# A change to a kernel

A Trainium2 kernel in raw Bass. Each change is traced through the code before it is run; then its result is given, and at the end why.

## The inputs

From the reference program:

~~~python
D_MODEL = 1024
BATCH = 1
SEQ = 512
DEPTH = 1
DEC_BATCH = 8
DEC_SEQ = 8
PAST_LEN = 2048
PAGE_SIZE = 128
HEAD_DIM = 64
D_ATTN = D_MODEL // 2
N_HEADS = D_ATTN // HEAD_DIM
N_KV_HEADS = N_HEADS // 4
GQA_GROUP = N_HEADS // N_KV_HEADS
KV_DIM = N_KV_HEADS * HEAD_DIM
N_BRANCH = 3
CMP_LEN = 32
CMP_STRIDE = 16
CMP_HIDDEN = HEAD_DIM
SEL_BLOCK = 64
N_SEL = 16
WINDOW = 512
ROT_DIM = HEAD_DIM // 4
ROPE_THETA = 500000.0
D_CONV = D_MODEL - D_ATTN
CONV_W = 3
D_MIX = D_ATTN + D_CONV
D_FF = ((8 * D_MODEL + 3 * 256 - 1) // (3 * 256)) * 256
N_IN = D_ATTN + 2 * N_BRANCH * KV_DIM + N_BRANCH * N_HEADS + 3 * D_CONV
Q_BLOCK = 64
EPS = 1e-6
NEG_INF = -1e30
SEL_BONUS = 1e3
kernel_name = 'hymba_nsa_shortconv_adaln_step'
~~~

The reference program's inputs, by name, type and shape:

~~~text
x_prompt: float32 [1, 512, 1024]
x_sample: float32 [8, 8, 1024]
cache_k_cmp: float32 [1, 160, 128, 2, 64]
cache_v_cmp: float32 [1, 160, 128, 2, 64]
cache_k_slc: float32 [1, 160, 128, 2, 64]
cache_v_slc: float32 [1, 160, 128, 2, 64]
state_k_win: float32 [1, 8, 512, 2, 64]
state_v_win: float32 [1, 8, 512, 2, 64]
state_conv: float32 [1, 8, 2, 512]
page_table: int32 [8, 16]
c_prompt: float32 [1, 1024]
c_sample: float32 [8, 1024]
w_ada: float32 [1, 1024, 6144]
b_ada: float32 [1, 6144]
ln1_g: float32 [1, 1024]
w_in: float32 [1, 1024, 2840]
q_norm_g: float32 [1, 64]
k_norm_g: float32 [1, 3, 64]
pe_cmp: float32 [1, 32, 64]
w_ck1: float32 [1, 2048, 64]
w_ck2: float32 [1, 64, 64]
w_cv1: float32 [1, 2048, 64]
w_cv2: float32 [1, 64, 64]
w_conv: float32 [1, 3, 512]
attn_out_g: float32 [1, 512]
conv_out_g: float32 [1, 512]
w_o: float32 [1, 1024, 1024]
ln2_g: float32 [1, 1024]
w_gu: float32 [1, 1024, 5632]
w_down: float32 [1, 2816, 1024]
~~~

## The kernel

This version passes the check below. Parts that the changes do not touch are left out, as marked.

~~~python
from contextlib import ExitStack
import concourse.bass as bass
import numpy as np
from concourse import mybir
ALU = mybir.AluOpType
ACT = mybir.ActivationFunctionType
AX = mybir.AxisListType.X
F32 = mybir.dt.float32
F32R = mybir.dt.float32r
I32 = mybir.dt.int32
U32 = mybir.dt.uint32
D = 1024
# ... lines 13 to 43 left out
FAST = [(f, m) for f in range(1, 4) for m in (1, 2)] + [(f, m) for f in range(1, 4) for m in (5, 6, 7, 4, 3)]
FAST += [(f, m) for f in range(4, NFT) for m in (1, 2, 5, 6, 7, 4, 3)]
NFAST = len(FAST)
PARTS = [(0, 1), (0, 2), (0, 0), (0, 3)] + FAST
AT = {x: q for q, x in enumerate(PARTS)}
NSLOT = len(PARTS)
MADE = {x: i + 1 for i, x in enumerate([(1, 7)] + [x for x in FAST if x[1] in (4, 5, 6, 7) and x != (1, 7)])}
# ... lines 51 to 53 left out
SEG_LOW = [(0, 4), (0, 5), (0, 8), (1, 4), (1, 8), (2, 8), (2, 4), (1, 5), (2, 5), (0, 7), (1, 7), (2, 7), (0, 6), (1, 6), (2, 6),
# ... lines 55 to 105 left out
def plan_banks():
# ... lines 107 to 183 left out
    before = len(ring)
# ... lines 185 to 191 left out
    keys = [("gu",) + x for x in FAST]
# ... lines 193 to 206 left out
def plan_weights():
# ... lines 208 to 212 left out
    c += [(("gu", f, 0), None) for f in range(NFT)]
    c += [(("dn", n, kc), None) for n in range(2) for kc in DN_KC[n]]
    return c
def decoder_kernel(nc, a, o):
# ... lines 217 to 219 left out
    with ExitStack() as ctx:
# ... lines 221 to 273 left out
        mem = sb("mem", 4 * TOK + 2048 + 7168)
# ... lines 275 to 376 left out
        x1_out, x1_first_out, x1_back, slot_high, slot_low, made, seg_sum, seg_mid, seg_last, seg_high, seg_low, first_silu, second_silu, t_made, c22_made, gu_done = (
            sem(n) for n in ("x1_out", "x1_first_out", "x1_back", "slot_high", "slot_low", "made", "seg_sum", "seg_mid", "seg_last", "seg_high", "seg_low",
# ... lines 379 to 407 left out
        def loads_of(i):
            key = chunks[i][0]
            return 32 if key[0] == "gu" or key[:2] == ("ada", 2) or (key[0] == "wo" and key[2] == 0) else 16
        def weights(pe, key):
            i = chunk_of[key]
            pe.wait_ge(w_loaded[i % WR], sum(loads_of(j) for j in range(i % WR, i + 1, WR)))
            return wch[:, i % WR]
# ... lines 415 to 428 left out
        def low(eng, dst, src, hi):
            return eng.tensor_tensor(dst, src, hi.bitcast(F32), ALU.subtract)
        def job1_read(eng, j):
# ... lines 432 to 434 left out
            elif x:
# ... lines 436 to 453 left out
        def reads_job(j):
            if j < NFT:
                return lambda eng: want_filled(eng, ("gu",) + FAST[-1])
# ... lines 457 to 474 left out
        def block_of(f, m):
            z = wch[:, chunk_of["gu", f, 0] % WR].rearrange("p k n -> p (k n)").rearrange("p (k x c) -> p k x c", k=8, x=2)
            kh, x = {1: (0, 0), 2: (1, 0), 3: (1, 1), 0: (0, 1)}[m]
            return z[:, 4 * kh:4 * kh + 4, x]
        def slot(q):
            return [z[q % 8].rearrange("p (k c) -> p k c", k=4) for z in (ring_raw, ring_hi, ring_lo)]
        def slot_raw(q):
            if q >= NSLOT:
                return wch[:, chunk_of["dn", 0, 0] % WR, q - NSLOT].rearrange("p (k c) -> p k c", k=4)
            f, m = PARTS[q]
            return block_of(f, m) if m < 4 else slot(q)[0]
        def want_slot(eng, q):
            if q >= 12:
                want_filled(eng, ("gu",) + PARTS[q - 8])
            elif q >= 8:
                want_filled(eng, ("gp", q // 2 - 2))
            elif q >= 5:
                want_filled(eng, ("wo", 1, 4))
# ... lines 493 to 529 left out
        def _(sp):
# ... lines 531 to 533 left out
            def load(i):
                if i >= WR:
# ... lines 536 to 538 left out
                    elif kind == "cv":
                        sp.wait_ge(lo1_ready, 6 + 2 * n + 2)
                    elif kind == "gu":
                        sp.wait_ge(slot_low, AT[n, 3] + 1)
                        if n:
                            sp.wait_ge(made, MADE[n, 4])
                    elif kind == "dn" and (n, kh) == (0, 0):
                        sp.wait_ge(slot_low, NSLOT + 4)
                    elif kind == "dn":
                        sp.wait_ge(lo_ready, 6 * n + DN_KC[n].index(kh))
                    elif kind == "pc":
                        want_filled(sp, ("xt", 16 + n, 3))
                    elif kind == "ada":
# ... lines 552 to 572 left out
                if kind == "gu":
# ... lines 574 to 663 left out
            g0, d0 = chunk_of["gu", 0, 0], chunk_of["dn", 0, 0]
# ... lines 665 to 684 left out
            want_filled(sp, ("gu",) + FAST[-1])
# ... lines 686 to 697 left out
        def _(pool):
# ... lines 699 to 722 left out
                    hidden_load(1)
                    for x, w in enumerate(("w_ck2", "w_cv2")):
                        pool.dma_start(w2[:, 64 * x:64 * x + 64], a[w][0]).then_inc(comp_w_loaded, 16)
                pool.indirect_dma_start(cring[:, slot_of(i), :], None, a[name].rearrange("l n (c s) k d -> (l n c) (s k d)", s=16),
                                        bass.IndirectOffsetOnAxis(idx[:, b:b + 1], 0)).then_inc(cache_loaded[slot_of(i)], 16)
                if i == 15:
                    constants_load()
            def page(i, name, b, h):
                pool.indirect_dma_start(cring[:, slot_of(i), 1024 * h:1024 * h + 1024], None,
                                        a[name].rearrange("l n (c h s) k d -> (l n c h) (s k d)", h=2, s=8),
                                        bass.IndirectOffsetOnAxis(idh[:, 8 * h + b:8 * h + b + 1], 0)
                                        ).then_inc((cache_loaded, cache_rest_loaded)[h][slot_of(i)], 16)
            pool.wait_ge(halves_ready, 1)
            for b in range(2):
                want_filled(pool, caches[12 + b][2])
            want_filled(pool, ("cv", 2, 1, 1))
            for gp in range(4):
                for h in range(2):
                    for b in range(2):
                        if gp:
                            want_filled(pool, ("T", gp - 1, 2 * h + 1, b))
                        page(16 + 4 * gp + b, "cache_k_slc", 2 * gp + b, h)
                if gp == 0:
                    want_filled(pool, ("cv", 2, 3, 1))
                window(gp, 0)
                if gp == 0:
                    for b in range(2):
                        want_filled(pool, caches[14 + b][2])
                else:
                    want_filled(pool, ("O", gp - 1, 0))
                for h in range(2):
                    for b in range(2):
                        page(18 + 4 * gp + b, "cache_v_slc", 2 * gp + b, h)
                window(gp, 1)
            def gates_load(l):
                for y in range(2):
                    at0, cols = (2 * l + y) * 32 * 512, slice(512 * y, 512 * y + 512)
                    pool.dma_start(gbc[:, 0, cols], bass.AP(g_rows.tensor, at0, [[0, 128], [1, 512]])).then_inc(gates_in, 16)
                    pool.dma_start(gbc[0:TS, 1, cols], bass.AP(g_rows.tensor, at0 + 512, [[512, NB], [0, NQ], [1, 512]])
                                   ).then_inc(gates_in, 16)
            want_emptied(pool, ("ada", 2))
            pool.dma_start(g_rows, arows[:, 1024:1536]).then_inc(gates_out, 16)
            for s in range(NST):
                t, br, gs = STEPS[s]
                pool.wait_ge(p_recip, s + 1)
                for k in range(NKV):
                    for j, g in enumerate(gs):
                        c, h, z = column(s, k, j), G * k + g, probs(s, k, j)
                        pool.tensor_scalar(z, z, pinv[:, c:c + 1], gate[:, t, h, 1 + br:2 + br], ALU.mult, ALU.mult).then_inc(p_scaled, 1)
                if s == GATES:
                    want_filled(pool, ("pS", GATES, 0))
                    pool.wait_ge(gates_out, 16)
                    gates_load(0)
            def sums(s):
                seg, a11, a12, a21, a22 = segment(s)
                for h in range(2):
                    want_emptied(pool, ("hT", SEGS[s][0], h))
                pool.tensor_tensor(s_raw[5][:, :, seg], a21, a22, ALU.add).then_inc(seg_sum, 1)
                pool.tensor_tensor(s_raw[7][:, :, seg], a11, a21, ALU.subtract).then_inc(seg_sum, 1)
                pool.wait_ge(seg_sum, 4 * s + 2)
                pool.tensor_tensor(s_raw[6][:, :, seg], a22, s_raw[7][:, :, seg], ALU.subtract).then_inc(seg_sum, 1)
                pool.wait_ge(seg_sum, 4 * s + 3)
                pool.tensor_tensor(a12, a12, s_raw[6][:, :, seg], ALU.subtract).then_inc(seg_sum, 1)
            def make(f, m):
                weights(pool, ("gu", f, 0))
                want_slot(pool, AT[f, m])
                dst = slot(AT[f, m])[0]
                if m == 5:
                    ins = pool.tensor_tensor(dst, block_of(f, 0), block_of(f, 1), ALU.subtract)
                elif m == 6:
                    pool.wait_ge(made, MADE[f, 5])
                    ins = pool.tensor_tensor(dst, block_of(f, 3), slot(AT[f, 5])[0], ALU.subtract)
                elif m == 7:
                    ins = pool.tensor_tensor(dst, block_of(f, 3), block_of(f, 0), ALU.subtract)
                else:
                    pool.wait_ge(made, MADE[f, 6])
                    ins = pool.tensor_tensor(dst, slot(AT[f, 6])[0], block_of(f, 2), ALU.subtract)
                ins.then_inc(made, 1)
            for t in range(3):
                pool.wait_ge(h_high, t + 1)
# ... lines 803 to 810 stand in the diff
                    want_emptied(pool, ("gu", f, 6))
                    if f > 1:
                        pool.wait_ge(gu_done, 2 * f - 2)
                    pool.tensor_tensor(t_sum, m1s[f % 3], m5s[f % 2], ALU.add).then_inc(t_made, 1)
                if m == 7:
# ... lines 816 to 822 stand in the diff
            for k in range(2):
                ins = copy(xcmp[u % 2 + (0 if u < 16 else 2)][64 * (i % 2):64 * (i % 2) + 64, 4 * (i // 2):4 * (i // 2) + 4, k, 0:n],
                           ps(key)[64 * k:64 * k + 64, :].rearrange("p (j c) -> p j c", j=4)[:, :, 0:n])
            frees(ins, key)
        @block.scalar
        def _(act):
            steps = [0]
            def link(ins):
                steps[0] += 1
                ins.then_inc(act_step, 1)
                act.wait_ge(act_step, steps[0])
            act.dma_start(cst[:, 0:C_ROPE], a["consts"][:, 0:C_ROPE]).then_inc(ident_loaded, 16)
            r0 = 0
            for name, n in (("ln1_g", 8), ("ln2_g", 8), ("attn_out_g", 4), ("conv_out_g", 4)):
                dst, src = rowb[r0:r0 + n, :], a[name].rearrange("l (k p) -> (l k) p", p=128)
                if name == "attn_out_g":
                    dst = dst.rearrange("g (k d) -> g k d", k=NKV)
                    src = a[name].rearrange("l (k g d) -> (l g) k d", k=NKV, g=G)
                act.dma_start(dst, src).then_inc(gains_loaded, 16)
                r0 += n
            act.dma_start(rowb[24:36, :], a["w_conv"].rearrange("l w (k p) -> (l w k) p", p=128)).then_inc(gains_loaded, 16)
            act.dma_start(rowb[36:52, :], a["pe_cmp"].rearrange("l (k s) d -> (l k) (s d)", s=2)).then_inc(gains_loaded, 16)
            act.dma_start(stc, a["state_conv"].rearrange("l b r f -> (l b r) f")).then_inc(conv_state_loaded, 16)
            act.wait_ge(c_loaded, 32)
            act.activation(scrow, crow, ACT.Silu).then_inc(scrow_ready, 1)
            act.wait_ge(cleared, 1)
            def spread(u):
                for i in (0, 2):
                    if 2 <= u < 16:
                        want_filled(act, ("pre", u - 2))
                    want_filled(act, ("xt", u, i))
                    spread_chunks(act.copy, u, i, CH if u < 16 else PCH)
            def second_chunks(u):
                n, m = (CH, NC) if u < 16 else (PCH, PNC)
                want_filled(act, ("pre", u))
                if u:
                    act.wait_ge(silu_ready, u)
                act.copy(half[:, :, 0:m], ps(("pre", u))[64:128, 0:2 * n].rearrange("p (k c) -> p k c", k=2)[:, :, 1:n]
                         ).then_inc(half_ready, 1)
            def hidden(u):
                m, x = (NC if u < 16 else PNC), u % 2
                want_emptied(act, ("pre", u))
                if u:
                    want_filled(act, ("cmp", u - 1))
                act.activation(slu[:, :, 0:m], half[:, :, 0:m], ACT.Silu, bias=pebt[:, x:x + 1]).then_inc(silu_ready, 1)
            def first_hidden(k):
                act.wait_ge(h1_mod, min(k + 1, 4))
                high(act.copy, h1hi[k][:, 0:TOK], hT[:, k]).then_inc(h1_hi, 1)
            def high_job1(j):
                if j >= 2:
                    job1_read(act, j - 2)
                for key, raw, hi, lo in job1_parts(j):
                    weights(act, key)
                    ins = high(act.copy, hi, raw)
                ins.then_inc(hi1_ready, 1)
            def nrm(group):
                act.wait_ge(nrm_square, NORM_GROUP[group][-1] + 1)
                c0, c1 = norm_cols(group)
                act.activation(hrt[:, c0:c1], hss[:, c0:c1], ACT.Sqrt, bias=epst[:, 0:1], scale=1.0 / HD
                               ).then_inc(nrm_root, 1)
            def sample_tail(n):
                w = min(512, TEND - 512 * n)
                want_filled(act, ("in", n, 4))
                if n:
                    want_emptied(act, ("in", n - 1, 4))
                act.copy(in_tail[:, 0:w], ps(("in", n, 4))[TS:2 * TS, 0:w]).then_inc(in_tail_ready, 1)
            spread(0)
            for u in range(16):
                if u < 15:
                    spread(u + 1)
                if 2 <= u <= 6:
                    t = u - 2
                    act.wait_ge(x_loaded[t], 16)
                    if t:
                        act.wait_ge(x_square, t)
                    act.activation(hbuf[0:TM[t], 0:D], xs[0:TM[t], t, :], ACT.Square, accum_out=small[0:TM[t], t:t + 1]
                                   ).then_inc(x_square, 1)
                if u == 6:
                    act.wait_ge(x_square, 5)
                    act.activation(small[:, 8:13], small[:, 0:5], ACT.Sqrt, bias=epst[:, 0:1], scale=1.0 / D).then_inc(x_root, 1)
# ... lines 903 to 992 left out
            def key_part(gp, c):
# ... lines 994 to 996 left out
                elif gp:
# ... lines 998 to 1043 left out
                    want_filled(act, ("PT", gp, i))
                    dst = pTw if i == 4 else pT[:, 4 * i:4 * i + 4, :]
                    frees(act.copy(dst, ps(("PT", gp, i))[:, :].rearrange("p (s n) -> p s n", s=4)), ("PT", gp, i))
                if more:
                    key_part(gp + 1, 0)
                    key_part(gp + 1, 1)
                    cmp_rows(gp + 1)
            cmp_prob(0)
            def out_square(t):
                want_filled(act, ("pO", t))
                act.activation(sqo, ps(("pO", t))[:, :], ACT.Square).then_inc(a_square, 1)
            for s in range(NST + LAG):
                if s in OUT_COPY:
                    t = OUT_COPY[s]
                    want_filled(act, ("ss", t))
                    frees(act.copy(ssr[:, 128 * t:128 * t + 128], ps(("ss", t))[:, 0:128]), ("ss", t))
                if s in CMP_TURN:
                    t = CMP_TURN[s]
                    for hh in range(2):
                        want_filled(act, ("pcPT", t, hh))
                        frees(act.copy(ppTc[:, 4 * hh:4 * hh + 4, :],
                                       ps(("pcPT", t, hh))[0:PNC, :].rearrange("p (h n) -> p h n", h=4)), ("pcPT", t, hh))
                if s in Q_TURN:
                    queries_high(Q_TURN[s])
                if s < NST:
                    for k in range(NKV):
                        want_emptied(act, ("pS", s, k))
                        for j in range(len(STEPS[s][2])):
                            z, c = probs(s, k, j), column(s, k, j)
                            act.activation(z, z, ACT.Exp, bias=pmin[:, c:c + 1], scale=-1.0, accum_out=psum[:, c:c + 1]).then_inc(p_soft, 1)
                if s >= LAG:
                    v = s - LAG
                    n = len(STEPS[v][2]) * (STEPS[v][0] + 1)
                    for k in range(NKV):
                        key = ("pPT", v, k)
                        want_filled(act, key)
                        frees(act.copy(ppT[(2 * v + k) % 4][:, 0:n, :], ps(key)[:, 0:128 * n].rearrange("p (k n) -> p k n", n=128)), key)
                if s in CMP_EXP:
                    cmp_prob(CMP_EXP[s])
                if s in OUT_SQUARE:
                    out_square(OUT_SQUARE[s])
                if s == SAMPLE_SQUARE:
                    act.wait_ge(attn_ready, 1)
                    link(act.activation(sqo[0:TS, :], pj[0:TS, 4, 0:512], ACT.Square, accum_out=small[0:TS, 4:5]))
                if s == ROOT:
                    want_emptied(act, ("ss", 2))
                    act.activation(ssr[:, 0:384], ssr[:, 0:384], ACT.Sqrt, bias=epst[:, 0:1], scale=1.0 / 512)
                    act.activation(small[0:TS, 12:13], small[0:TS, 4:5], ACT.Sqrt, bias=epst[0:TS, 0:1], scale=1.0 / 512).then_inc(a_root, 1)
            out_square(3)
            want_filled(act, ("ss", 3))
            frees(act.activation(ssr[:, 384:512], ps(("ss", 3))[:, 0:128], ACT.Sqrt, bias=epst[:, 0:1], scale=1.0 / 512), ("ss", 3))
            def second_half(t):
                want_filled(act, ("hT", t, 1))
                cols = slice(128 * t, 128 * t + 128)
                for k in range(4, 8):
                    ins = act.activation(rawP[:, k, cols], ps(("hT", t, 1))[:, 128 * (k - 4):128 * (k - 3)],
                                         ACT.Identity, bias=mod[:, 1, 1, k, 0:1], scale=mod[:, 1, 0, k, 0:1])
                frees(ins, ("hT", t, 1))
                want_emptied(act, ("hT", t, 1))
                if t < 3:
                    c = early_cols(t)
                    high(act.copy, s_hi[2][:, :, c], rawP[:, 4:8, c]).then_inc(h_high, 1)
                if t > 1:
                    seg, _, _, _, a22 = segment(t - 2)
                    high(act.copy, s_hi[4][:, :, seg], a22).then_inc(seg_high, 1)
            def sums_high(s, m):
                seg = segment(s)[0]
                if m in (4, 8):
                    if s == 2:
                        act.wait_ge(last_mod, 1)
                    else:
                        want_emptied(act, ("hT", SEGS[s][0], 0))
                else:
                    act.wait_ge((seg_sum, seg_mid, seg_last)[s], 1 + (5, 7, 6, 3).index(m))
                high(act.copy, s_hi[m][:, :, seg], raw_of(s, m)).then_inc(seg_high, 1)
            def slot_cast(q):
                if q >= NSLOT:
                    weights(act, ("dn", 0, 0))
                    want_slot(act, q)
                elif PARTS[q][1] < 4:
# ... lines 1124 to 1129 stand in the diff
                reads_job(j - 2)(act)
                n, _, kc, nk = down_job(j)
                weights(act, ("dn", n, kc))
                for raw, hi, lo in job_parts(j):
                    ins = high(act.copy, hi, raw)
                ins.then_inc(hi_ready, 1)
                if j != KEPT:
                    want_done(act, 4 * kc + nk - 1)
                    for raw, hi, lo in job_acts(j):
                        ins = high(act.copy, hi[:, :, 0:TOK], raw)
                    ins.then_inc(hi_ready, 1)
            def first_acts(k0, k1):
                want_filled(act, ("gu", NFT - 1, 2))
                for k in range(k0, k1):
                    want_done(act, k)
                    raw, hi, _ = job_acts(NFT)[k]
                    high(act.copy, hi[:, :, 0:TOK], raw).then_inc(first_high, 1)
            for t in range(5):
                if t == 4:
                    second_half(3)
                if True:
                    act.wait_ge(x1_ready, 5 + t + 1)
                    if t:
                        act.wait_ge(x1_square, t)
                    if t >= 2:
                        want_filled(act, ("hT", t - 2, 1))
                    act.activation(xnb[0:TM[t], t % 2, :], xin[t][0:TM[t], :], ACT.Square, accum_out=small[0:TM[t], 16 + t:17 + t]
                                   ).then_inc(x1_square, 1)
                    act.wait_ge(x1_square, t + 1)
                    act.activation(small[0:TM[t], 24 + t:25 + t], small[0:TM[t], 16 + t:17 + t], ACT.Sqrt,
                                   bias=epst[0:TM[t], 0:1], scale=1.0 / D).then_inc(x1_root, 1)
                if 1 <= t < 4:
                    second_half(t - 1)
                if t in (1, 2):
                    slot_cast(2 * t - 2)
                    slot_cast(2 * t - 1)
                if t == 3:
                    act.wait_ge(x1_first_out, 32)
                    sums_high(0, 8)
                    slot_cast(4)
                    for m in (5, 7, 6):
                        sums_high(0, m)
            act.wait_ge(x1_inv, 1)
            act.activation(xnb[0:TS, 0, :], xin[4][0:TS, :], ACT.Copy, scale=small[0:TS, 28:29]).then_inc(x1n_ready, 1)
            def first_copy(f):
                key = ("gu", f, 1)
                want_filled(act, key)
                if f >= 3:
                    want_done(act, f - 3)
                frees(act.copy(m1s[f % 3], ps(key)[:, 0:HALF]), key)
            def plain_silu(i, dst):
                want_filled(act, ("gp", i))
                frees(act.activation(dst, ps(("gp", i))[:, 0:HALF], ACT.Silu), ("gp", i))
            slot_cast(5)
            sums_high(1, 8)
            plain_silu(0, c11s[0])
            sums_high(2, 8)
            sums_high(2, 4)
            slot_cast(6)
            first_copy(1)
            sums_high(1, 5)
            sums_high(1, 7)
            sums_high(2, 5)
            slot_cast(7)
            sums_high(1, 6)
# ... lines 1195 to 1204 stand in the diff
            first_copy(3)
            slot_cast(12)
            slot_cast(13)
            for p, (f, m) in enumerate(FAST):
                key = ("gu", f, m)
                if p < 6:
                    continue
                if m == 1:
                    first_copy(f)
                if m == 5:
                    want_filled(act, key)
                    if f >= 2:
                        want_done(act, f - 2)
                    frees(act.copy(m5s[f % 2], ps(key)[:, 0:HALF]), key)
                    want_emptied(act, ("gu", f, 2))
                    act.activation(c11s[f % 3], c11s[f % 3], ACT.Silu).then_inc(first_silu, 1)
                if m == 3:
                    want_emptied(act, ("gu", f, 4))
                    act.activation(c21, c21, ACT.Silu).then_inc(second_silu, 1)
                slot_cast(p + 8)
                if NFAST - 5 <= p < NFAST - 1:
                    first_acts(p - NFAST + 5, p - NFAST + 6)
            def down_tail(n):
                want_filled(act, ("dn", n, 4))
                if n:
                    want_emptied(act, ("dn", 0, 4))
                act.copy(dn_tail, ps(("dn", n, 4))[TS:2 * TS, :]).then_inc(dn_tail_ready, 1)
            for j in range(NFT + 1, NFT + 7):
                high_job(j)
            down_tail(0)
            for j in range(NFT + 7, NFT + 12):
                high_job(j)
            down_tail(1)
        @block.vector
        def _(dve):
            steps = [0]
            def link(ins):
                steps[0] += 1
                ins.then_inc(dve_step, 1)
                dve.wait_ge(dve_step, steps[0])
            link(dve.memset(epst[:, :], EPS))
            link(dve.memset(small[:, :], 1.0))
            link(dve.memset(hss[:, :], 1.0))
            link(dve.memset(cT[:, :], 0.0))
            dve.memset(sel32[:, :], 0.0).then_inc(cleared, 1)
            dve.wait_ge(cleared, 1)
            def evac(key, dst, src):
                want_filled(dve, key)
                frees(dve.tensor_copy(dst, src), key)
            dve.wait_ge(pages_loaded, 16)
            dve.tensor_copy(ptf.rearrange("p (n r) -> p n r", r=8), pti.unsqueeze(2).to_broadcast([NB, 16, 8])).then_inc(pages_spread, 1)
            dve.wait_ge(ident_loaded, 16)
            want_filled(dve, ("pages",))
            frees(dve.scalar_tensor_tensor(idx[:, :], ps(("pages",))[:, 0:NB], 8.0, cst[:, C_P8:C_P8 + 1].to_broadcast([128, NB]),
                                           ALU.mult, ALU.add), ("pages",))
            def x_normed(t):
                dve.tensor_scalar(xs[0:TM[t], t, :], xs[0:TM[t], t, :], small[0:TM[t], 16 + t:17 + t], None, ALU.mult
                                  ).then_inc(xn_ready, 1)
            def mod_cols(l):
                key = ("mod", l)
                want_filled(dve, key)
                v = ps(key)[:, :].rearrange("p (c x m b) -> p x m c b", c=4, x=2, m=2)
                scale, shift = (mod[:, l, x].rearrange("p (m c) b -> p m c b", m=2) for x in range(2))
                link(dve.tensor_copy(shift, v[:, 0, :, :, 0:9]))
                for m in range(2):
                    ins = dve.scalar_tensor_tensor(scale[:, m], v[:, 1, m, :, 0:9], 1.0,
                                                   colT[:, 8 * l + 4 * m:8 * l + 4 * m + 4].unsqueeze(2).to_broadcast([128, 4, 9]),
                                                   ALU.add, ALU.mult)
                frees(ins, key)
            def ada_rows(g):
                dst = arows[:, 512 * g:512 * g + 512]
                want_filled(dve, ("ada", g))
                frees(dve.tensor_tensor(dst, ps(("ada", g))[:, :], dst, ALU.add), ("ada", g))
            def low_job1(j):
                dve.wait_ge(hi1_ready, j + 1)
                for key, raw, hi, lo in job1_parts(j):
                    ins = low(dve, lo, raw, hi)
                ins.then_inc(lo1_ready, 1)
            def first_modulated():
                for t in range(5):
# ... lines 1285 to 1396 left out
            def norm_apply(i):
# ... lines 1398 to 1414 left out
                dve.tensor_tensor(x1, r[0], r[1], ALU.subtract)
# ... lines 1416 to 1488 left out
            def cmp_rank(gp):
# ... lines 1490 to 1492 left out
                link(dve.tensor_tensor(rk1.rearrange("p (j i) -> p j i", j=NC1), vi, vj, ALU.subtract))
# ... lines 1494 to 1555 left out
            def key_part(gp, c):
                if c >= 2:
                    want_filled(dve, ("S", gp, c - 2))
                elif gp:
# ... lines 1560 to 1583 left out
            def cmp_shifted():
                link(dve.tensor_reduce(small[:, 160:168], pcp, AX, ALU.max))
                dve.tensor_tensor(pcp, pcp, small[:, 160:168].unsqueeze(2).to_broadcast([128, 8, PNC]), ALU.subtract
# ... lines 1587 to 1785 left out
            def sums_low(s, m):
                seg = segment(s)[0]
                if m in (7, 6):
                    dve.wait_ge((seg_sum, seg_mid, seg_last)[s], {7: 3, 6: 4}[m])
                dve.wait_ge(seg_high, SEG_HIGH.index((s, m)) + 1)
                low(dve, s_lo[m][:, :, seg], raw_of(s, m), s_hi[m][:, :, seg]).then_inc(seg_low, 1)
            def sum_made(s, m):
                seg, a11, a12, a21, a22 = segment(s)
                count = (seg_sum, seg_mid, seg_last)[s]
                if m == 5:
                    ins = dve.tensor_tensor(s_raw[5][:, :, seg], a21, a22, ALU.add)
                elif m == 7:
                    ins = dve.tensor_tensor(s_raw[7][:, :, seg], a11, a21, ALU.subtract)
                elif m == 6:
                    dve.wait_ge(count, 2)
                    ins = dve.tensor_tensor(s_raw[6][:, :, seg], a22, s_raw[7][:, :, seg], ALU.subtract)
                else:
                    dve.wait_ge(count, 3)
                    ins = dve.tensor_tensor(a12, a12, s_raw[6][:, :, seg], ALU.subtract)
                ins.then_inc(count, 1)
            def slot_rest(q):
                dve.wait_ge(slot_high, q + 1)
                if q < NSLOT and PARTS[q][1] == 5:
                    dve.wait_ge(made, MADE[PARTS[q][0], 6])
                if q < NSLOT and PARTS[q][1] == 6:
                    dve.wait_ge(made, MADE[PARTS[q][0], 4])
                low(dve, slot(q)[2], slot_raw(q), slot(q)[1]).then_inc(slot_low, 1)
            def low_job(j):
                dve.wait_ge(hi_ready, weights_high(j))
                for raw, hi, lo in job_parts(j):
                    ins = low(dve, lo, raw, hi)
                if j != KEPT:
                    dve.wait_ge(hi_ready, weights_high(j) + 1)
                    for raw, hi, lo in job_acts(j):
                        ins = low_wide(dve, raw, hi, lo)
                ins.then_inc(lo_ready, 1)
            def first_lows(k0, k1):
                for k in range(k0, k1):
                    dve.wait_ge(first_high, k + 1)
                    low_wide(dve, *job_acts(NFT)[k]).then_inc(first_low, 1)
            dve.wait_ge(stored, 16 * N_STORED)
            dve.wait_ge(kvc_stored, 32)
            dve.wait_ge(xin_loaded, 80)
            for n in range(2):
                cols = slice(512 * n, 512 * n + 512)
                for t in range(6):
                    if n and t == 5:
                        sums_low(0, 8)
                        want_emptied(dve, ("hT", 3, 1))
                        sum_made(1, 5)
                        sum_made(1, 7)
                    if n and t:
                        second_norm(t - 1)
                        if t == 4:
                            sums_low(0, 4)
                            slot_rest(4)
                            sums_low(0, 5)
                    if t < 5:
                        key, i, P = ("wo", n, t), 5 * n + t, TM[t]
                        want_filled(dve, key)
                        dve.wait_ge(gates_in, 64)
                        if i:
                            dve.wait_ge(x1_ready, i)
                        frees(dve.tensor_tensor(x1t[0:P, :], ps(key)[0:P, :], gbc[0:P, t // 4, cols], ALU.mult), key)
                        want_emptied(dve, key)
                        dve.tensor_tensor(xin[t][0:P, cols], x1t[0:P, :], xin[t][0:P, cols], ALU.add).then_inc(x1_ready, 1)
                    if n and 1 <= t < 5:
                        first_half(t - 1)
                    if n and t in (2, 3):
                        slot_rest(2 * t - 4)
                        slot_rest(2 * t - 3)
            sums_low(1, 4)
            sum_made(1, 6)
            slot_rest(5)
            key = ("hT", 4, 0)
            want_filled(dve, key)
            v = rawS.rearrange("p k (b q) -> p k b q", b=8)
            A, B = (mod[:, 1, x, :, 1:9].unsqueeze(3).to_broadcast([128, 8, 8, 8]) for x in range(2))
            frees(dve.tensor_tensor(v, ps(key)[:, :].rearrange("p (k b q) -> p k b q", k=8, b=8), A, ALU.mult), key)
            want_emptied(dve, key)
            dve.tensor_tensor(v, v, B, ALU.add).then_inc(last_mod, 1)
            dve.wait_ge(last_mod, 1)
            sums_low(1, 8)
            sums_low(2, 8)
            sums_low(2, 4)
            def plain_product(i, gated, dst):
# ... lines 1872 to 1890 stand in the diff
                want_emptied(dve, ("gu", f, 1))
                if f >= 3:
                    want_done(dve, f - 3)
                frees(dve.tensor_tensor(c11s[f % 3], ps(key)[:, 0:HALF], m1s[f % 3], ALU.add), key)
            sums_low(2, 7)
# ... lines 1896 to 1910 stand in the diff
                if p < 7:
                    continue
                if m == 2:
                    first_result(f)
                if m == 6:
                    want_filled(dve, key)
                    want_emptied(dve, ("gu", f, 2))
                    frees(dve.tensor_tensor(m1s[f % 3], ps(key)[:, 0:HALF], m1s[f % 3], ALU.add), key)
                if m == 7:
                    want_filled(dve, key)
                    want_emptied(dve, ("gu", f, 6))
                    if f > 1:
                        dve.wait_ge(gu_done, 2 * f - 2)
                    frees(dve.tensor_tensor(u3, ps(key)[:, 0:HALF], m1s[f % 3], ALU.add), key)
                if m == 4:
                    want_filled(dve, key)
                    want_emptied(dve, ("gu", f, 7))
                    frees(dve.tensor_tensor(c21, u3, ps(key)[:, 0:HALF], ALU.subtract), key)
                if m == 3:
                    want_filled(dve, key)
                    dve.wait_ge(t_made, f)
                    frees(dve.tensor_tensor(t_sum, ps(key)[:, 0:HALF], t_sum, ALU.add), key)
                slot_rest(p + 7)
                if p == 8:
                    first_result(3)
                if m == 3:
                    want_emptied(dve, key)
                    dve.wait_ge(first_silu, f)
                    if f == 3:
                        dve.wait_ge(x1_first_out, 32)
                        dve.wait_ge(x1_out, 48)
                    dve.tensor_tensor(actT[:, f, 0:HALF], c11s[f % 3], t_sum, ALU.mult).then_inc(gu_done, 1)
                    dve.wait_ge(second_silu, f)
                    dve.wait_ge(c22_made, f)
                    dve.tensor_tensor(actT[:, f, HALF:TOK], c21, m5s[f % 2], ALU.mult).then_inc(gu_done, 1)
                if NFAST - 4 <= p:
                    first_lows(p - NFAST + 4, p - NFAST + 5)
            slot_rest(NSLOT + 3)
            for j in range(NFT + 1, NFT + 7):
                low_job(j)
            dve.wait_ge(gates_back, 64)
            dve.wait_ge(x1_back, 80)
            def down_out(n, i):
                t, cols = DN_ORDER[i], slice(512 * n, 512 * n + 512)
                key, P = ("dn", n, t), TM[t]
                want_filled(dve, key)
                if t == 4:
                    dve.wait_ge(dn_tail_ready, n + 1)
                    frees(dve.tensor_tensor(dn_tail, dn_tail, ps(key)[0:P, :], ALU.add), key)
                    want_emptied(dve, key)
                    link(dve.tensor_tensor(yt[0:P, i % 2, :], dn_tail, gbc[0:P, 1, cols], ALU.mult))
                else:
                    frees(dve.tensor_tensor(yt[0:P, i % 2, :], ps(key)[0:P, :], gbc[0:P, 0, cols], ALU.mult), key)
                    want_emptied(dve, key)
                dve.tensor_tensor(xs[0:P, t, cols], yt[0:P, i % 2, :], xs[0:P, t, cols], ALU.add).then_inc(out_ready, 1)
            for i in range(3):
                down_out(0, i)
            low_job(NFT + 7)
            for i in range(3, 5):
                down_out(0, i)
            for j in range(NFT + 8, NFT + 12):
                low_job(j)
            for i in range(5):
                down_out(1, i)
        @block.tensor
        def _(pe):
            def turn(dst, src):
                P = src.shape[0]
                return pe.transpose(dst, src, ident[0:P, 0:P])
            def products(dst, pairs, first, last):
                for k, ((sh, sl), (mh, ml)) in enumerate(pairs):
                    pe.matmul(dst, sh, ml, start=first and k == 0, stop=False)
                    pe.matmul(dst, sl, mh, start=False, stop=False)
                    ins = pe.matmul(dst, sh, mh, start=False, stop=last and k == len(pairs) - 1)
                return ins
            def products_tail(dst, pairs, first, last):
                for k, (s, (mh, ml)) in enumerate(pairs):
                    pe.matmul(dst, s, ml, start=first and k == 0, stop=False)
                    ins = pe.matmul(dst, s, mh, start=False, stop=last and k == len(pairs) - 1)
                return ins
# ... lines 1991 to 1998 left out
            def ada_step(g, kk):
# ... lines 2000 to 2002 left out
                w = weights(pe, ("ada", g, kk))
# ... lines 2004 to 2032 left out
            def turn_chunks(u):
# ... lines 2034 to 2036 left out
                else:
                    xc = weights(pe, ("pc", u - 16, 0)).rearrange("p k n -> p (k n)").rearrange("p (s n) -> p s n", s=16)
# ... lines 2039 to 2443 left out
            def project_conv(n, t):
                key = ("wo", n, t)
                want_free(pe, key)
                wt = weights(pe, ("wo", n, 1))
                for kk in range(4):
                    pe.matmul(ps(key)[0:TM[t], :], vT[:, kk, 128 * t:128 * t + TM[t]], wt[:, kk, :], start=kk == 0, stop=False)
            def project_heads(n, t):
# ... lines 2451 to 2455 left out
                wt = weights(pe, ("wo", n, 0))
# ... lines 2457 to 2482 left out
            def fast_product(p):
                f, m = FAST[p]
                key = ("gu", f, m)
                if f == 1 and m > 2:
                    pe.wait_ge(seg_low, SEG_LOW.index((2, m)) + 1)
                pe.wait_ge(slot_low, AT[f, m] + 1)
                want_free(pe, key)
                _, hi, lo = slot(AT[f, m])
                fills(products(ps(key)[:, 0:HALF], [((hi[:, k], lo[:, k]), (s_hi[m][:, k], s_lo[m][:, k])) for k in range(4)],
                               True, True), key)
            def plain_step(i):
# ... lines 2494 to 2497 left out
                if i == 2:
                    pe.wait_ge(seg_low, SEG_LOW.index((2, 4)) + 1)
# ... lines 2500 to 2502 left out
                for m, q in zip(((1, 2), (8, 4))[rows], (2 * cols, 2 * cols + 1)):
                    _, hi, lo = slot(q)
# ... lines 2505 to 2529 left out
            for p in range(2, NFAST):
# ... lines 2531 to 2584 left out
    arrays, ins, outs = {}, {}, {}
# ... lines 2586 to 2589 left out
        ins[name] = nc.dram_tensor(f"in_{name}", x.shape, _mybir.dt.from_np(x.dtype), kind="ExternalInput").ap()
# ... lines 2591 to 2595 left out
~~~

## The check

Each version is built for the chip and then run in the instruction-level simulator with its race detector on. The run must end, and the outputs must be finite and agree with the reference within bounds. A version can fail by a data race, a semaphore race, a deadlock, NaN or inf, wrong values, a read of memory that it has not written, or a refusal by the build. The simulator fills memory that was never written with NaN and refuses most reads of bytes that still belong to an earlier tile.

## Change 1, to the kernel above

~~~diff
--- before.py
+++ after.py
@@ -803,8 +803,7 @@
                 c = early_cols(t)
                 low(pool, s_lo[2][:, :, c], rawP[:, 4:8, c], s_hi[2][:, :, c]).then_inc(h_low2, 1)
             sums(0)
-            for m in (7, 5, 6):
-                make(1, m)
+            pool.wait_ge(seg_low, SEG_LOW.index((2, 3)) + 1)
             for p, (f, m) in enumerate(FAST):
                 if m == 6:
                     want_emptied(pool, ("gu", f, 5))
@@ -816,7 +815,7 @@
                     want_emptied(pool, ("gu", f, 7))
                     pool.wait_ge(t_made, f)
                     pool.tensor_tensor(m5s[f % 2], u3, m5s[f % 2], ALU.add).then_inc(c22_made, 1)
-                if 0 < p < NFAST - 8 and FAST[p + 8][1] >= 4:
+                if 2 < p < NFAST - 8 and FAST[p + 8][1] >= 4:
                     make(*FAST[p + 8])
         def spread_chunks(copy, u, i, n):
             key = ("xt", u, i)
@@ -1124,6 +1123,8 @@
                     weights(act, ("gu", PARTS[q][0], 0))
                     want_slot(act, q)
                 else:
+                    if PARTS[q][0] == 1:
+                        want_slot(act, q)
                     act.wait_ge(made, MADE[PARTS[q]])
                 high(act.copy, slot(q)[1], slot_raw(q)).then_inc(slot_high, 1)
             def high_job(j):
@@ -1195,10 +1196,10 @@
             sums_high(2, 7)
             sums_high(2, 6)
             plain_silu(2, c21)
+            slot_cast(8)
+            slot_cast(9)
             for s in range(3):
                 sums_high(s, 3)
-            slot_cast(8)
-            slot_cast(9)
             first_copy(2)
             slot_cast(10)
             slot_cast(11)
@@ -1872,19 +1873,39 @@
                 want_emptied(dve, ("gp", i - 1))
                 want_filled(dve, ("gp", i))
                 frees(dve.tensor_tensor(dst, gated, ps(("gp", i))[:, 0:HALF], ALU.mult), ("gp", i))
+            def first_made(m):
+                weights(dve, ("gu", 1, 0))
+                dst = slot(AT[1, m])[0]
+                if m == 7:
+                    ins = dve.tensor_tensor(dst, block_of(1, 3), block_of(1, 0), ALU.subtract)
+                elif m == 5:
+                    ins = dve.tensor_tensor(dst, block_of(1, 0), block_of(1, 1), ALU.subtract)
+                elif m == 6:
+                    dve.wait_ge(made, MADE[1, 5])
+                    ins = dve.tensor_tensor(dst, block_of(1, 3), slot(AT[1, 5])[0], ALU.subtract)
+                else:
+                    dve.wait_ge(made, MADE[1, 6])
+                    ins = dve.tensor_tensor(dst, slot(AT[1, 6])[0], block_of(1, 2), ALU.subtract)
+                ins.then_inc(made, 1)
             plain_product(1, c11s[0], actT[:, 0, 0:HALF])
-            slot_rest(6)
             sum_made(2, 5)
+            first_made(7)
             sums_low(1, 5)
             sum_made(2, 7)
+            slot_rest(6)
+            first_made(5)
             slot_rest(7)
             sums_low(2, 5)
             sum_made(2, 6)
             sums_low(0, 7)
             sums_low(1, 7)
+            first_made(6)
             dve.wait_ge(h_low2, 3)
             sum_made(1, 3)
             sum_made(2, 3)
+            slot_rest(8)
+            slot_rest(9)
+            first_made(4)
             def first_result(f):
                 key = ("gu", f, 2)
                 want_filled(dve, key)
@@ -1896,15 +1917,13 @@
             for s in range(3):
                 sums_low(s, 6)
             first_result(1)
-            slot_rest(8)
-            slot_rest(9)
             plain_product(3, c21, actT[:, 0, HALF:TOK])
             slot_rest(10)
-            for s in range(3):
-                sums_low(s, 3)
             slot_rest(11)
             first_result(2)
             slot_rest(12)
+            for s in range(3):
+                sums_low(s, 3)
             slot_rest(13)
             for p, (f, m) in enumerate(FAST):
                 key = ("gu", f, m)
~~~

### Trace

1. The hunks in order.
 - Pool: `make(1, m)` for 7, 5, 6 is replaced by a wait on `seg_low`.
 - Pool loop: the guard `0 < p` becomes `2 < p`.
 - ACT `slot_cast`: `want_slot` is added for made parts of f = 1.
 - ACT order: `slot_cast(8)` and `slot_cast(9)` go ahead of `sums_high(s, 3)`.
 - DVE: `first_made` writes raw slots of f = 1 and increments `made`; `slot_rest(6)`, `slot_rest(8)` and `slot_rest(9)` move.
 - DVE: `sums_low(s, 3)` moves from after `slot_rest(10)` to after `slot_rest(12)`.

2. The numbering. FAST begins (1,1),(1,2),(2,1),(2,2),(3,1),(3,2),(1,5),(1,6),(1,7),(1,4),(1,3),(2,5). With four entries ahead of it in PARTS, AT gives (1,5)=10, (1,6)=11, (1,7)=12, (1,4)=13, (1,3)=14, (2,5)=15. MADE gives (1,7)=1, (1,5)=2, (1,6)=3, (1,4)=4, (2,5)=5. `first_made` runs in the order 7, 5, 6, 4, so its increments bring `made` to 1, 2, 3, 4, as MADE says.

3. Does Pool still produce everything else exactly once? The call is `make(*FAST[p + 8])`. Trip p=1 would make FAST[9]=(1,4), now on DVE; p=2 names (1,3), which has m below 4. Trip p=3 makes (2,5), p=4 (2,6), p=5 (2,7), p=6 (2,4). The guard 2 < p therefore drops only (1,4). Nothing is missing or doubled, and the upper limit is untouched.

4. Can two engines' increments of `made` mix? Pool's first increment is for (2,5). Before its loop stands `pool.wait_ge(seg_low, SEG_LOW.index((2, 3)) + 1)`. DVE raises `seg_low` for (2,3) after `first_made(4)` in its program. The Trainium skill (PSUM page) states that the VectorE queue is strict FIFO and that an engine-attached update fires on completion, so the (2,3) count comes after the fourth `made`. The remaining entries of SEG_LOW are left out, but the DVE order of `sums_low` calls is unchanged relative to one another: (2,7), three of 6, then three of 3. Any waiter at 1 to 4 is met by DVE alone, and at 5 onward by Pool.

5. Same-engine hazards in `first_made`. Part 6 reads `slot(AT[1, 5])[0]` after `made` 2, and part 4 reads slot 11 after `made` 3. Both are explicit waits; the Trainium skill's VectorE page says that the DRAIN after each op does not by itself make a read after write safe. Parts 7 and 5 read only `block_of(1, ...)`, after `weights(dve, ("gu", 1, 0))`. The formulas equal those in `make`: 0−1, 3−slot5, 3−0, slot6−2. Values agree.

6. Does DVE overwrite a raw slot in use, now that it lacks `want_slot`? The destinations are ring_raw[2], [3], [4], [5]. For m below 4 `slot_raw` returns `block_of`, so slots 0 to 9 never use ring_raw, and q=10 to 13 are its first occupants. Earlier tenants could share the memory; the printed gate for q at 5 and above is `want_filled(eng, ("wo", 1, 4))`, and DVE has already waited for and drained wo(1,4). DVE has also passed `slot_rest(5)`, the hT(4,0) drain and `plain_product(1)`. The layout of ring_raw is left out, so no aliasing is shown.

7. The high and low slots are different: ring_hi[2] holds q=2, which the plain products read. The old `make` carried that wait for ACT through `made`. The added `want_slot(act, q)` restores it: q=10 and 11 wait for gp 3, q=12 for gu (1,1), q=13 for gu (1,2). `slot_rest(q)` waits `slot_high >= q + 1`, behind ACT's wait. For f above 1 Pool's `make` still calls `want_slot` ahead of `made`. Closed.

8. Later overwrites. Pool's (2,4), q=18, writes ring_raw[2]; it waits for gu (1,5) filled, which needs `slot_low` 11, which `slot_rest(10)` gives only after `made` 3, when part 6 has read slot 10. Slot 11 is guarded the same way with `made` 4. The reload over chunk gu 1 waits `slot_low` 15 and `made` 4, together after every DVE read of the block.

9. Is there a cycle between ACT and DVE? DVE `slot_rest(8)` needs ACT `slot_cast(8)`. Ahead of that ACT needs `sums_high(2, 6)`, so `seg_last` 3, given by `sum_made(2, 6)` earlier on DVE; `first_copy(1)`, so slot 4, already low; and `plain_silu(2)`, so gp 2, which needs `seg_low` for (2,4), also earlier on DVE. `slot_cast(8)` wants gp 2, just consumed. ACT's `sums_high(s, 3)` then needs `sum_made(1, 3)` and `sum_made(2, 3)`, which precede `slot_rest(8)` on DVE. `first_made(4)` comes before any DVE wait on `slot_cast(10)`. No cycle appears.

10. Could PE hold gp 2 behind a bank that DVE frees only in `first_result(1)`, now after `slot_rest(8)`? PE's order between the plain steps and the first two fast products, and the bank plan, are left out. The printed lines do not show such a tie.

11. Pool now sleeps until `seg_low` reaches (2,3), after `slot_rest(12)`. DVE there needs `slot_cast(12)`, which follows `first_copy(3)`: gu (3,1) filled, needing `slot_low` 9, and product 0 done, needing `plain_product(3)`. Neither needs Pool's `made` 5 or `t_made`. The first consumer of `made` 5 outside Pool is `slot_cast(15)` at p=7. PE's wait for (1,3) at p=10 needs `seg_low` of (2,3), reached on DVE before the FAST loop. Pool's own h_low2 updates and `sums(0)` stand before the wait, so DVE's `h_low2` wait is served.

12. Legality. `first_made` is a two-input fp32 `tensor_tensor` in SBUF over the same views that Pool used; VectorE can execute it. All inputs are full-partition views, so the quadrant rule of the VectorE page does not bite. Moved `slot_rest(6)` delays only gu (2,1), on which DVE does not wait before it.

13. Weighing. No fault was found that is certain. The riskiest access is DVE's early write into ring_raw[2] to [5] without `want_slot`, closed by first occupancy and DVE's own wo(1,4) wait; next is the shared `made`, closed by Pool's `seg_low` wait. The remaining doubt is the unprinted PE order and memory layout. A pass is forecast.

Verdict before the run: it passes the check (chance of passing: 80 in 100).

### Result

The version failed with a data race.

~~~text
RaceCondition: Single-core race (core 0)
WRITE(mem) without proper synchronization with prior op READ(ring_lo4_61) which is PE instruction #2979, but this WRITE is only synchronized with PE instructions through #2977.
Prior Instruction I-9357 :  PE Matmult out=[dt.float32@bank2_set:[[512, 128], [1, 288]]] in=[dt.float32r@s0_1_69_set:[[1152, 128], [1, 288]], dt.float32r@ring_lo4_61_set:[[512, 128], [1, 128]]] start_tensor_calc=False stop_tensor_calc=False tile_size=(128, 128) tile_position=(0, 0) 
Current Instruction I-4389 : DVE TensorTensor wait:S[w_loaded3]>=224 out=[dt.float32@mem_set+7680:[[11520, 128], [1, 512]]] in=[dt.float32@wring_set+7296:[[8192, 128], [256, 4], [1, 128]], dt.float32@wring_set+6272:[[8192, 128], [256, 4], [1, 128]]] op=AluOpType.subtract  update:S[made]++1
~~~

## Trying a fix

The DVE write waiting for `w_loaded3` and raising `made` is `first_made(7)`: blocks 3 minus 0, into slot AT[1,7]=12, ring index 12 % 8 = 4, at `mem` +7680. It overlaps `ring_lo4`, which PE #2979 still reads for a 288-column product, likely fast product 0 on slot 4. So `ring_raw` and `ring_lo` likely share storage; `slot_rest` agrees, holding the low write of parts 5 and 6 until their raw readers are counted in `made`. Step 6 called `ring_raw[4]` free for a first tenant. The change dropped `want_slot` when it replaced `make`; ACT's added wait comes too late for the raw write. Parts 5, 6 and 4 have the same slip. All four need PE's last reads before writing, so the wait belongs inside `first_made`.

~~~diff
--- before.py
+++ after.py
@@ -1876,4 +1876,5 @@
             def first_made(m):
                 weights(dve, ("gu", 1, 0))
+                want_slot(dve, AT[1, m])
                 dst = slot(AT[1, m])[0]
                 if m == 7:
~~~

Slot 12 now waits for gu (1,1), slots 10 and 11 for gp 3, slot 13 for gu (1,2), which are the old gates of `make`. The new risk is a deadlock: DVE waits for gp 3 before `sum_made(2, 6)`, on which ACT's `plain_silu(2)` depends, and before `first_result(1)`. That locks only if gp 3 reuses the bank of gp 2 or gu (1,2), or follows work needing later DVE steps. Six such keys fit eight banks, so a pass is likely. Chance of passing: 82 in 100.

The patched version passed the check.

The run confirms that one `want_slot(dve, AT[1, m])` in `first_made` is enough to pass; it was not run on a chip. It restores real order and cures the fault. It gives up the early raw writes: DVE now waits for gp 3 before `sum_made(2, 6)`. ACT's added `want_slot` for f = 1 is redundant through `made`. "Six such keys fit eight banks" guessed at the left-out bank plan.

## Why change 1 failed

The deciding rule comes from the printed `want_slot`: a slot's next tenant waits until PE has filled the product that reads the old one. For q = 12 that is `want_filled(eng, ("gu",) + PARTS[q - 8])`. Before the change Pool's `make` took this wait ahead of the raw write, and DVE and ACT inherited it through `made`. The message shows the raw write of slot 12 landing on bytes of `ring_lo` at index 4. The allocations are left out, so the same overlap for slots 10, 11 and 13 is inferred from `slot` and `slot_rest`.

A chip could be harmed: the Trainium skill's overview says engines run in parallel and synchronize only through semaphores, so PE can load overwritten weights.

The trace in hindsight. Step 6 went wrong: "q=10 to 13 are its first occupants". It counted only raw tenants. It also cited the gate for q of 5 and above, `("wo", 1, 4)`, although q = 12 and 13 take the branch `q >= 12`, and q = 10 and 11 take the gp 3 branch.

Step 7 set the high and low slots apart from the raw ones, "The high and low slots are different", and closed on ACT's `want_slot`. That wait guards ACT's write of the high part and does not hold back DVE's write of the raw part.

The printed `slot_rest` was the clue: `dve.wait_ge(made, MADE[PARTS[q][0], 6])` before the low of part 5 has a purpose only if that write destroys raw data still to be read. Step 8 relied on `made` counts of this kind without asking why `slot_rest` waits for them.

Step 13 therefore named the right access and closed it wrongly. The numbering and the `made` counts in steps 2 to 4 hold.

To carry over. When a producer moves to another engine, carry over its slot-free wait before the write itself or show another order that covers the last read, and test "first occupant" against every view of that slot; a wait that guards an otherwise harmless write is a sign that views share bytes.
